# Stick-breaking attention: float32r high and low halves for the suffix-sum and column-sum matmuls, with the tensor, vector and GPSIMD loops reordered to match

A Trainium2 kernel in raw Bass, reviewed for correctness before it was run.

## The reference

~~~python
import math
import jax, jax.numpy as jnp
from jax import lax
import numpy as np
D_MODEL = 1024
BATCH = 1
SEQ = 1024
DEPTH = 2
DEC_BATCH = 1
DEC_SEQ = 32
PAST_LEN = 512
CHUNK = 64
QBLK = 128
PLE_DIM = 256
ROPE_THETA = 500000.0
EPS = 1e-6
NEG_INF = -1e30
A_HEADS = 8
A_DH = 64
A_WIDTH = A_HEADS * 2 * A_DH
A_ROT = A_DH // 4
B_HEADS = 16
B_DH = 64
B_WIDTH = B_HEADS * B_DH
N_A = (DEPTH + 1) // 2
N_B = DEPTH // 2
kernel_name = 'hybrid_diffattn_stickbreak_stream_step'
def _rmsnorm(x, g):
    xf = x.astype(jnp.float32)
    y = xf * lax.rsqrt(jnp.mean(xf * xf, axis=-1, keepdims=True) + EPS)
    return (y * g.astype(jnp.float32)).astype(x.dtype)
def _rope(x, pos):
    half = A_ROT // 2
    inv = ROPE_THETA ** (-jnp.arange(half, dtype=jnp.float32) * 2.0 / A_ROT)
    ang = pos.astype(jnp.float32)[:, None] * inv[None, :]
    shape = (1, x.shape[1]) + (1,) * (x.ndim - 3) + (half,)
    c = jnp.cos(ang).reshape(shape)
    s = jnp.sin(ang).reshape(shape)
    xf = x.astype(jnp.float32)
    x1 = xf[..., :half]
    x2 = xf[..., half:A_ROT]
    out = jnp.concatenate([x1 * c - x2 * s, x2 * c + x1 * s, xf[..., A_ROT:]], axis=-1)
    return out.astype(x.dtype)
def _sweep(block_fn, q, q_pos):
    b, t = q.shape[:2]
    if t <= QBLK:
        return block_fn(q, q_pos)
    nb = t // QBLK
    qb = jnp.moveaxis(q.reshape((b, nb, QBLK) + q.shape[2:]), 1, 0)
    pb = q_pos.reshape(nb, QBLK)
    ob = lax.map(lambda a: block_fn(a[0], a[1]), (qb, pb))
    return jnp.moveaxis(ob, 0, 1).reshape((b, t) + ob.shape[3:])
def _with_past(new, past, pos):
    if past is None:
        return new, pos
    k_pos = jnp.concatenate([jnp.arange(past.shape[1], dtype=jnp.int32), pos])
    return jnp.concatenate([past.astype(new.dtype), new], axis=1), k_pos
def _diff_attn(h, pos, w_in, lq1, lk1, lq2, lk2, sub_g, w_out, lam_init, k_past, v_past):
    b, t, _ = h.shape
    q, k, v, g = jnp.split(h @ w_in, 4, axis=-1)
    q = _rope(q.reshape(b, t, A_HEADS, 2, A_DH), pos)
    k = _rope(k.reshape(b, t, A_HEADS, 2, A_DH), pos)
    v = v.reshape(b, t, A_HEADS, 2 * A_DH)
    k_all, k_pos = _with_past(k, k_past, pos)
    v_all, _ = _with_past(v, v_past, pos)
    f32 = jnp.float32
    lam = (jnp.exp(jnp.sum(lq1.astype(f32) * lk1.astype(f32)))
           - jnp.exp(jnp.sum(lq2.astype(f32) * lk2.astype(f32))) + lam_init)
    kf = k_all.astype(f32)
    vf = v_all.astype(f32)
    k_chunk = k_pos // CHUNK
    def block(qb, qpb):
        s = jnp.einsum('bqhcd,bkhcd->bhcqk', qb.astype(f32), kf) * (A_DH ** -0.5)
        mask = k_chunk[None, :] <= (qpb // CHUNK)[:, None]
        pr = jax.nn.softmax(jnp.where(mask, s, NEG_INF), axis=-1)
        w = pr[:, :, 0] - lam * pr[:, :, 1]
        return jnp.einsum('bhqk,bkhe->bqhe', w, vf)
    o = _sweep(block, q, pos)
    o = _rmsnorm(o, sub_g) * (1.0 - lam_init)
    o = o.reshape(b, t, A_WIDTH).astype(h.dtype) * jax.nn.silu(g)
    return o @ w_out, k, v
def _stick_breaking(h, pos, w_in, w_out, k_past, v_past):
    b, t, _ = h.shape
    q, k, v, g = jnp.split(h @ w_in, 4, axis=-1)
    q = q.reshape(b, t, B_HEADS, B_DH)
    k = k.reshape(b, t, B_HEADS, B_DH)
    v = v.reshape(b, t, B_HEADS, B_DH)
    k_all, k_pos = _with_past(k, k_past, pos)
    v_all, _ = _with_past(v, v_past, pos)
    f32 = jnp.float32
    kf = k_all.astype(f32)
    vf = v_all.astype(f32)
    def block(qb, qpb):
        z = jnp.einsum('bqhd,bkhd->bhqk', qb.astype(f32), kf) * (B_DH ** -0.5)
        valid = k_pos[None, :] < qpb[:, None]
        log_keep = jnp.where(valid, jax.nn.log_sigmoid(-z), 0.0)
        after = lax.cumsum(log_keep, axis=3, reverse=True) - log_keep
        a = jnp.where(valid, jnp.exp(jax.nn.log_sigmoid(z) + after), 0.0)
        return jnp.einsum('bhqk,bkhd->bqhd', a, vf)
    o = _sweep(block, q, pos)
    o = o.reshape(b, t, B_WIDTH).astype(h.dtype) * jax.nn.silu(g)
    return o @ w_out, k, v
def _trunk(x, p, pos, a_norm_g, a_w_in, a_lam_q1, a_lam_k1, a_lam_q2, a_lam_k2, a_subln_g, a_w_out,
           b_norm_g, b_w_in, b_w_out, ple_w_proj, ple_w_gate, final_norm_g,
           a_k_past, a_v_past, b_k_past, b_v_past):
    ak, av, bk, bv = [], [], [], []
    for i in range(DEPTH):
        j = i // 2
        if i % 2 == 0:
            lam_init = 0.8 - 0.6 * math.exp(-0.3 * i)
            y, k, v = _diff_attn(_rmsnorm(x, a_norm_g[j]), pos, a_w_in[j], a_lam_q1[j], a_lam_k1[j],
                                 a_lam_q2[j], a_lam_k2[j], a_subln_g[j], a_w_out[j], lam_init,
                                 None if a_k_past is None else a_k_past[j],
                                 None if a_v_past is None else a_v_past[j])
            ak.append(k)
            av.append(v)
        else:
            y, k, v = _stick_breaking(_rmsnorm(x, b_norm_g[j]), pos, b_w_in[j], b_w_out[j],
                                      None if b_k_past is None else b_k_past[j],
                                      None if b_v_past is None else b_v_past[j])
            bk.append(k)
            bv.append(v)
        x = x + y
        x = x + jax.nn.sigmoid(x @ ple_w_gate[i]) * (p[i] @ ple_w_proj[i])
    return _rmsnorm(x, final_norm_g), jnp.stack(ak), jnp.stack(av), jnp.stack(bk), jnp.stack(bv)
def setup_inputs(seed: int = 0) -> dict:
    key = jax.random.key(seed)
    ks = jax.random.split(key, 24)
    f32 = jnp.float32
    def nrm(k, shape, scale=1.0):
        return jax.random.normal(k, shape, f32) * scale
    return {
        'x_prompt': nrm(ks[0], (BATCH, SEQ, D_MODEL)),
        'x_sample': nrm(ks[1], (DEC_BATCH, DEC_SEQ, D_MODEL)),
        'cache_a_k': nrm(ks[2], (N_A, DEC_BATCH, PAST_LEN, A_HEADS, 2, A_DH)),
        'cache_a_v': nrm(ks[3], (N_A, DEC_BATCH, PAST_LEN, A_HEADS, 2 * A_DH)),
        'cache_b_k': nrm(ks[4], (N_B, DEC_BATCH, PAST_LEN, B_HEADS, B_DH)),
        'cache_b_v': nrm(ks[5], (N_B, DEC_BATCH, PAST_LEN, B_HEADS, B_DH)),
        'p_prompt': nrm(ks[6], (DEPTH, BATCH, SEQ, PLE_DIM)),
        'p_sample': nrm(ks[7], (DEPTH, DEC_BATCH, DEC_SEQ, PLE_DIM)),
        'a_norm_g': 1.0 + nrm(ks[8], (N_A, D_MODEL), 0.02),
        'a_w_in': nrm(ks[9], (N_A, D_MODEL, 4 * A_WIDTH), D_MODEL ** -0.5),
        'a_lam_q1': nrm(ks[10], (N_A, A_DH), 0.1),
        'a_lam_k1': nrm(ks[11], (N_A, A_DH), 0.1),
        'a_lam_q2': nrm(ks[12], (N_A, A_DH), 0.1),
        'a_lam_k2': nrm(ks[13], (N_A, A_DH), 0.1),
        'a_subln_g': 1.0 + nrm(ks[14], (N_A, 2 * A_DH), 0.02),
        'a_w_out': nrm(ks[15], (N_A, A_WIDTH, D_MODEL), A_WIDTH ** -0.5),
        'b_norm_g': 1.0 + nrm(ks[16], (N_B, D_MODEL), 0.02),
        'b_w_in': nrm(ks[17], (N_B, D_MODEL, 4 * B_WIDTH), D_MODEL ** -0.5),
        'b_w_out': nrm(ks[18], (N_B, B_WIDTH, D_MODEL), B_WIDTH ** -0.5),
        'ple_w_proj': nrm(ks[19], (DEPTH, PLE_DIM, D_MODEL), PLE_DIM ** -0.5),
        'ple_w_gate': nrm(ks[20], (DEPTH, D_MODEL, D_MODEL), D_MODEL ** -0.5),
        'final_norm_g': 1.0 + nrm(ks[21], (D_MODEL,), 0.02),
    }
def reference(x_prompt, x_sample, cache_a_k, cache_a_v, cache_b_k, cache_b_v, p_prompt, p_sample,
              a_norm_g, a_w_in, a_lam_q1, a_lam_k1, a_lam_q2, a_lam_k2, a_subln_g, a_w_out,
              b_norm_g, b_w_in, b_w_out, ple_w_proj, ple_w_gate, final_norm_g):
    pos_p = jnp.arange(x_prompt.shape[1], dtype=jnp.int32)
    pos_s = cache_a_k.shape[2] + jnp.arange(x_sample.shape[1], dtype=jnp.int32)
    y_prompt, ak_p, av_p, bk_p, bv_p = _trunk(
        x_prompt, p_prompt, pos_p, a_norm_g, a_w_in, a_lam_q1, a_lam_k1, a_lam_q2, a_lam_k2,
        a_subln_g, a_w_out, b_norm_g, b_w_in, b_w_out, ple_w_proj, ple_w_gate, final_norm_g,
        None, None, None, None)
    y_sample, ak_s, av_s, bk_s, bv_s = _trunk(
        x_sample, p_sample, pos_s, a_norm_g, a_w_in, a_lam_q1, a_lam_k1, a_lam_q2, a_lam_k2,
        a_subln_g, a_w_out, b_norm_g, b_w_in, b_w_out, ple_w_proj, ple_w_gate, final_norm_g,
        cache_a_k, cache_a_v, cache_b_k, cache_b_v)
    return (y_prompt, y_sample, ak_p, av_p, bk_p, bv_p, ak_s, av_s, bk_s, bv_s)
_drawn_inputs = setup_inputs
def setup_inputs(seed=0):
    import zlib
    import numpy as np
    out = dict(_drawn_inputs(seed))
    spreads = {}
    factors = {'a_norm_g': 2.985,
     'a_lam_q1': 8.0,
     'a_subln_g': 7.198,
     'b_norm_g': 8.066,
     'final_norm_g': 7.545,
     'cache_a_v': 2.882,
     'cache_b_k': 2.742,
     'a_lam_q2': 3.006}
    for name, (base, spread) in spreads.items():
        noise = np.random.default_rng([zlib.crc32(name.encode()), seed]).standard_normal(out[name].shape)
        drawn = base * np.exp(spread * noise) if base else spread * noise
        out[name] = __import__('jax').numpy.asarray(drawn.astype(out[name].dtype))
    for name, factor in factors.items():
        out[name] = (out[name] * factor).astype(out[name].dtype)
    return out
~~~

## The kernel before

This version passed the check below.

Parts that the change does not touch are left out, as marked.

~~~python
import math
from contextlib import ExitStack
import numpy as np
import concourse.bass as bass
from concourse import mybir
F32 = mybir.dt.float32
F32R = mybir.dt.float32r
ACT = mybir.ActivationFunctionType
ALU = mybir.AluOpType
AX = mybir.AxisListType
P = 128
D = 1024
KT = D // P
SEQ, DEC, PAST = 1024, 32, 512
ROWS = SEQ + DEC
NT = SEQ // P
PADDED = SEQ + P
GROUPS = D // P
DH = 64
STAGES = 4
PB = PAST // P
PLE = 256
PT = PLE // P
CHUNK = 64
EPS = 1e-6
QC = 512
NEG = -1e30
SOFT_MAX = 40.0
TURN_BANKS = 3
CHUNKS = [(0, QC), (QC, QC), (SEQ, DEC)]
GC = ROWS // 3
GATES = [(c * GC, GC) for c in range(3)]
GATED = (2, 3, 3)
TILES = [(t, P) for t in range(NT)] + [(NT, DEC)]
OUT_SLOTS = STAGES * QC // D
CREDIT = 1
# ... lines 37 to 48 left out
def semaphores(nc, ctx, name, per):
    made = {x: nc.alloc_semaphore(f"{name}_{x}") for x in per}
# ... lines 51 to 66 left out
def norm_phase(nc, top, name, x_in, gain, ident, h, w_in, stage):
    with ExitStack() as ctx:
        sb = lambda n, s, dt=F32: ctx.enter_context(nc.sbuf_tensor(f"{name}_{n}", s, dt))
# ... lines 70 to 76 left out
        ps = ctx.enter_context(nc.psum_tensor(f"{name}_ps", [P, 2, KT, P], F32))
        per = {"gain": 16, "x_even": 16, "x_odd": 16, "sum": 2, "log": 2, "rstd": 2, "h": 2,
            "turned": 2, "high": 2, "low": 2, "staged": 16, "fill": 1}
        S = semaphores(nc, ctx, name, per)
# ... lines 81 to 153 left out
def attention_layer(nc, top, name, h, w_in, k_past, v_past, k_out, v_out, o_dram, w_out, consts, stage, core):
    ident = consts["ident"]
    with ExitStack() as ctx:
        sb = lambda n, s, dt=F32: ctx.enter_context(nc.sbuf_tensor(f"{name}_{n}", s, dt))
        pb = lambda n, s: ctx.enter_context(nc.psum_tensor(f"{name}_{n}", s, F32))
# ... lines 159 to 178 left out
        S = semaphores(nc, ctx, name, table)
        rows_ready = core.ROWS
        B = dict(tok=tok, qk=qk, kpt=kpt, vp=vp, gate=gate, gtmp=gtmp, o=o, pj=pj, acc=acc, sc=sc,
# ... lines 182 to 305 left out
        def _(dve):
# ... lines 307 to 317 left out
            def body(r, more):
# ... lines 319 to 343 left out
                def next_weights(k):
                    if more:
                        split_w_low(dve, r + 1, k)
                    else:
                        dve.wait_ge(S["out_high"], k + 1 + 1)
                        dve.tensor_tensor(out_weights(h, 1, k), out_raw(k), out_weights(h, 0, k).bitcast(F32),
                                          ALU.subtract).then_inc(S["out_low"], 1)
                core.vector(dve, at, S, B, next_weights, (gate_clamp, gate_soft))
            groups(dve, body)
        @block.gpsimd
        def _(pool):
            pool.wait_ge(S["fill"], 1 + 1)
            def body(r, more):
                at = Count(table, r)
                def gate_product(c):
                    c0, cn = GATES[c]
                    g = gate[:, c0:c0 + cn]
                    pool.wait_ge(S["g_sig"], at.next("g_sig"))
                    pool.tensor_tensor(g, g, gtmp[:, c % 2, 0:cn], ALU.mult).then_inc(S["g_done"], 1)
                core.gpsimd(pool, at, S, B, gate_product)
            groups(pool, body)
        @block.tensor
        def _(pe):
            pe.wait_ge(S["fill"], 1 + 1)
            def body(r, more):
                at = Count(table, r)
                pe.wait_ge(S["w_low"], at.all("w_low"))
                pe.wait_ge(S[core.PJ_LEFT], at.before(core.PJ_LEFT))
                def project(t, n):
                    pe.wait_ge(S["tok_ready"], at.nth("tok_ready", t - 1))
# ... lines 374 to 378 left out
                def turn(n):
                    if n == 0:
                        pe.wait_ge(S["o_ready"], at.before("o_ready"))
                    if n >= TURN_BANKS:
                        pe.wait_ge(S["turned_low"], at.nth("turned_low", n - TURN_BANKS + 1))
# ... lines 384 to 401 left out
                def gate_project(c):
                    c0, cn = GATES[c]
                    if c == 0:
                        pe.wait_ge(S[core.G_LEFT], at.before(core.G_LEFT))
                    else:
                        core.gate_free(pe, at, S, c)
# ... lines 408 to 418 left out
class DifferentialAttention:
    UNITS = [(qb * P, P, (qb + 1) * P) for qb in range(NT)] + [(SEQ, DEC, PAST + DEC)]
    CHUNK_END = {3: 0, 7: 1, 8: 2}
    GATE_AT = (0, 3, 4)
    ROWS, PJ_LEFT, G_LEFT = "rope", "moved", "rstd"
    GATE_BANK, STORED, PV = (2, 2, 2), (0, 1, 2), 3
    TABLE = dict(rope=9, pool_link=9, scores=18, neg_max=18, probs=18, weights=9, w_turned=14, moved=14,
# ... lines 426 to 454 left out
    def var_bank(c, B):
        return B["sc"][:, 1, :] if c == 2 else B["pj"][:, 2, :]
    def gpsimd(self, pool, at, S, B, gate_product):
        tok, ra = B["tok"], B["ra"]
        for t, n in TILES:
            pool.wait_ge(S["tok_ready"], at.next("tok_ready"))
            pool.wait_ge(S["rope"], at.nth("rope", t))
            x = tok[0:n, t, 0:2 * P].rearrange("p (c d) -> p c d", d=DH)
            xc, xs = ra[0:n, 0], ra[0:n, 1]
            pool.tensor_tensor(xc, x[:, :, 0:16], self.cos[0:n, t], ALU.mult)
            pool.tensor_tensor(xs, x[:, :, 0:16], self.sin[0:n, t], ALU.mult).then_inc(S["pool_link"], 1)
            pool.wait_ge(S["pool_link"], at.next("pool_link"))
            pool.tensor_tensor(x[:, :, 0:8], xc[:, :, 0:8], xs[:, :, 8:16], ALU.subtract)
            pool.tensor_tensor(x[:, :, 8:16], xc[:, :, 8:16], xs[:, :, 0:8], ALU.add).then_inc(S["rope"], 1)
        for c in range(3):
            gate_product(c)
    def tensor(self, pe, at, S, B, gate_project):
        sc, pj, acc, wt, p = B["sc"], B["pj"], B["acc"], B["wt"], B["p"]
        ring = [0]
        def score(u, c):
# ... lines 475 to 479 left out
            else:
                pe.wait_ge(S["probs"], at.before("probs"))
                pe.wait_ge(S["turned_low"], at.nth("turned_low", NT + 1 if u else 1))
            if n < P:
# ... lines 484 to 492 left out
        def turn_weights(u):
            q0, n, nk = self.UNITS[u]
            pe.wait_ge(S["weights"], at.nth("weights", u + 1))
            for k0, nb, rows in self.groups_of(u):
# ... lines 497 to 505 left out
                ring[0] += 1
        def values(c):
            c0, cn = CHUNKS[c]
            if c == 0:
                pe.wait_ge(S["turned_low"], at.all("turned_low"))
                pe.wait_ge(S["o_ready"], at.before("o_ready"))
            elif c == 1:
                pe.wait_ge(S["o_ready"], at.nth("o_ready", 1))
            else:
                pe.wait_ge(S["probs"], at.all("probs"))
            pe.wait_ge(S["moved"], at.nth("moved", sum(len(self.groups_of(u)) for u in range({0: 4, 1: 8, 2: 9}[c]))))
            out = self.sums_bank(c, B)
            if c == 2:
# ... lines 519 to 529 left out
        def variance(c):
# ... lines 531 to 536 left out
            pe.matmul(self.var_bank(c, B)[:, 0:cn], B["mean"][:, :], B["gtmp"][:, c % 2, 0:cn], start=True,
                      stop=True).then_inc(S["var"], 1)
        for u in range(NT + 1):
            for c in range(2):
# ... lines 541 to 555 left out
    def scalar(self, act, at, S, B, next_weights, gate):
# ... lines 557 to 559 left out
        def probs(u, c):
            q0, n, nk = self.UNITS[u]
            if u >= 3:
                act.wait_ge(S["w_turned"], at.nth("w_turned", sum(len(self.groups_of(x)) for x in range(u - 2))))
            act.wait_ge(S["neg_max"], at.next("neg_max"))
            act.activation(p[c][u % (3 - c)][0:n, 0:nk], self.scores_of(u, c, B),
                                  ACT.Exp, bias=B["nm"][0:n, u % 2, c:c + 1],
                                  accum_out=B["sums"][0:n, u % 2, c:c + 1]).then_inc(S["probs"], 1)
        def move(u):
            q0, n, nk = self.UNITS[u]
# ... lines 570 to 572 left out
            for k0, nb, rows in self.groups_of(u):
                act.wait_ge(S["w_turned"], at.next("w_turned"))
                bank = B["pj"][0:rows, ring[0] % 2, 0:nb * n].rearrange("p (b n) -> p b n", n=n)
                out = B["wt_sample"][0:rows, k0:k0 + nb, :] if u == NT else wt[0:rows, k0:k0 + nb, off:off + n]
                act.activation(out, bank, ACT.Copy).then_inc(S["moved"], 1)
                ring[0] += 1
        def square(c):
# ... lines 580 to 583 left out
        def norm(c):
            c0, cn = CHUNKS[c]
            act.wait_ge(S["var"], at.next("var"))
            act.wait_ge(S[f"o_stored{c}"], at.before(f"o_stored{c}"))
            r = B["o"][:, c0:c0 + cn]
            act.activation(r, self.var_bank(c, B)[:, 0:cn], ACT.Ln, bias=B["eps"][:, 0:1]).then_inc(S["log"], 1)
            act.wait_ge(S["log"], at.next("log"))
            act.activation(r, r, ACT.Exp, scale=-0.5).then_inc(S["rstd"], 1)
        for u in range(NT + 1):
            if u == NT:
# ... lines 594 to 620 left out
    def vector(self, dve, at, S, B, next_weights, gate):
        sc, p, mx, nm, sums = B["sc"], B["p"], B["mx"], B["nm"], B["sums"]
        def maxima(u, c):
# ... lines 624 to 630 left out
            dve.wait_ge(S["dve_link"], at.next("dve_link"))
            dve.tensor_scalar(nm[0:n, u % 2, c:c + 1], mx[0:n, u % 2, c:c + 1], -1.0, None, ALU.mult).then_inc(S["neg_max"], 1)
        def combine(u):
            q0, n, nk = self.UNITS[u]
# ... lines 635 to 638 left out
            dve.wait_ge(S["dve_link"], at.next("dve_link"))
            dve.tensor_scalar(s[:, 1:2], s[:, 1:2], self.neg_lam[0:n, 0:1], None, ALU.mult).then_inc(S["dve_link"], 1)
            dve.wait_ge(S["dve_link"], at.next("dve_link"))
            dve.tensor_scalar(b, b, s[:, 1:2], None, ALU.mult).then_inc(S["dve_link"], 1)
            dve.wait_ge(S["dve_link"], at.next("dve_link"))
            dve.scalar_tensor_tensor(out=a, in0=a, scalar=s[:, 0:1], in1=b, op0=ALU.mult, op1=ALU.add).then_inc(S["weights"], 1)
        def finish(c):
            c0, cn = CHUNKS[c]
            out = B["o"][:, c0:c0 + cn]
            dve.wait_ge(S["rstd"], at.next("rstd"))
            dve.wait_ge(S["g_done"], at.nth("g_done", GATED[c]))
            dve.tensor_tensor(out, self.sums_bank(c, B)[:, 0:cn], out, ALU.mult).then_inc(S["dve_link"], 1)
            dve.wait_ge(S["dve_link"], at.next("dve_link"))
            dve.scalar_tensor_tensor(out=out, in0=out, scalar=self.gain[:, 0:1],
                                            in1=B["gate"][:, c0:c0 + cn], op0=ALU.mult, op1=ALU.mult).then_inc(S["o_ready"], 1)
        gate_clamp, gate_soft = gate
        for u in range(NT + 1):
# ... lines 656 to 675 left out
        finish(2)
class StickBreaking:
    UNITS = ([(0, b, hd) for b in range(4) for hd in range(2)] + [(2, 0, 0)]
             + [(1, b, hd) for b in range(8) for hd in range(2)])
    N = len(UNITS)
    PAIRS = [(0, b) for b in range(4)] + [(2, 0)] + [(1, b) for b in range(8)]
    NP = len(PAIRS)
    BANKS = 3
    WEIGHTS_AT = range(3, 11)
    SB = PB + 1
    SN = SB * DEC
    ROWS, PJ_LEFT, G_LEFT = "tok_ready", "pv", "keep"
    GATE_BANK, STORED, PV = (2, 1, 0), (0, 2, 1), 13
    CARRIED = sum(c < 2 and b > 0 for c, b in PAIRS)
    DIAG = sum(c < 2 and b >= 4 * c for c, b, _ in UNITS)
    TABLE = dict(z=N, clamped=N, exp=N, log=N, soft=N, after=N, a=N, sums=CARRIED, keep=CARRIED, scaled=CARRIED,
                 added=NP - 1, dve_link=DIAG + 5)
    def __init__(self, masks):
        self.masks = masks
    def memory(self, sb):
        return dict(m=[sb(f"m{i}", [P, QC]) for i in range(3)], s=[sb(f"s{i}", [P, QC]) for i in range(4)],
                    a=[sb(f"a{i}", [P, QC]) for i in range(4)], keep=[sb(f"keep{i}", [P, QC]) for i in range(2)],
                    rs=sb("rs", [P, 2, PB, DEC]), hide=sb("hide", [P, P], F32R),
                    unit=sb("unit", [P, P], F32R))
    def prepare(self, dve, B):
        dve.tensor_scalar(B["hide"][:, :], self.masks["strict"][:, :], -1.0, -NEG, ALU.add, ALU.mult)
        dve.tensor_copy(B["unit"][:, :], B["ident"][:, :])
    @staticmethod
    def gate_free(pe, at, S, c):
        pe.wait_ge(S["tok_ready"], at.nth("tok_ready", NT - 1 + c))
    def units(self, i):
        c, b = self.PAIRS[i]
        return [s for s, x in enumerate(self.UNITS) if x[0:2] == (c, b)]
    def pair(self, s):
        return self.PAIRS.index(self.UNITS[s][0:2])
    def through(self, i):
        return self.units(i)[-1] + 1
    def carried(self, i):
        return sum(c < 2 and b > 0 for c, b in self.PAIRS[0:i + 1])
    def added(self, i):
        return sum(c < 2 for c, b in self.PAIRS[0:i + 1])
    def span(self, c, b):
        q = max(0, b * P - c * QC)
        return q, QC - q, b >= 4 * c
    def views(self, s, B):
        c, b, hd = self.UNITS[s]
        if c == 2:
            first = 2 * (self.pair(s) % self.BANKS)
            wide = lambda x: x[:, 0:2 * self.SN].rearrange("p (h n) -> p h n", h=2)
            return B["sc"][:, first:first + 2, 0:self.SN], wide(B["m"][s % 3]), wide(B["s"][s % 4]), wide(B["a"][s % 4])
        q = self.span(c, b)[0]
        return tuple(x[:, q:] for x in (self.bank(s, B), B["m"][s % 3], B["s"][s % 4], B["a"][s % 4]))
    def bank(self, s, B):
        slot = 2 * (self.pair(s) % self.BANKS) + self.UNITS[s][2]
        return B["sc"][:, slot, :] if slot < 4 else B["pj"][:, slot - 4, :]
    def tensor(self, pe, at, S, B, gate_project):
        sc, acc, qk = B["sc"], B["acc"], B["qk"]
        tri, ones = self.masks["neg_tri"], self.masks["neg_ones"]
        def scores(i):
            c, b = self.PAIRS[i]
            q = 0 if c == 2 else self.span(c, b)[0]
            if i >= self.BANKS:
                pe.wait_ge(S["a"], at.nth("a", self.through(i - self.BANKS)))
            else:
                pe.wait_ge(S["a"], at.before("a"))
            if i == 0:
                pe.wait_ge(S["turned_low"], at.nth("turned_low", NT + 1))
            if i == 2:
                pe.wait_ge(S["g_raw"], at.all("g_raw"))
            if c == 2:
                pe.wait_ge(S["turned_low"], at.all("turned_low"))
# ... lines 747 to 754 left out
                return
            high, low = qk
            for n, (x, y) in enumerate(((high, high), (low, high), (high, low))):
                for s in self.units(i):
                    hd = self.UNITS[s][2]
                    f = slice(hd * DH, (hd + 1) * DH)
                    last = pe.matmul(self.bank(s, B)[:, q:], x[f, 1, b * P:(b + 1) * P],
                                     y[f, 0, c * QC + q:(c + 1) * QC], start=n == 0, stop=n == 2,
                                     skip_group_check=True)
                    if n == 2:
                        last.then_inc(S["z"], 1)
        def after(s):
            c, b, hd = self.UNITS[s]
            slot, _, sp, _ = self.views(s, B)
            add = dict(start=False, stop=True, skip_group_check=True)
            pe.wait_ge(S["soft"], at.nth("soft", s + 1))
            if c == 2:
                for hd in range(2):
                    pe.matmul(slot[:, hd, PB * DEC:], B["unit"][:, :], B["hide"][:, 0:DEC], **add)
                    pe.matmul(slot[:, hd, 0:PB * DEC], ones[:, :], B["rs"][:, hd].rearrange("p b n -> p (b n)"), **add)
                    last = pe.matmul(slot[:, hd, :], tri[:, :], sp[:, hd, :], **add)
            else:
                if self.span(c, b)[2]:
                    pe.matmul(slot[:, 0:P], B["unit"][:, :], B["hide"][:, :], **add)
                last = pe.matmul(slot, tri[:, :], sp, **add)
            last.then_inc(S["after"], 1)
        def column_sums(i):
            c, b = self.PAIRS[i]
            n = self.carried(i)
            if n == 1:
                pe.wait_ge(S["g_raw"], at.nth("g_raw", 1))
            else:
                pe.wait_ge(S["keep"], at.nth("keep", n - 1))
            q = self.span(c, b)[0]
            for s in self.units(i):
                hd = self.UNITS[s][2]
                last = pe.matmul(B["pj"][hd * DH:(hd + 1) * DH, 2, q:], ones[:, 0:DH], self.views(s, B)[2],
                                 start=True, stop=True, skip_group_check=True)
            last.then_inc(S["sums"], 1)
        def values(i):
            c, b = self.PAIRS[i]
            pe.wait_ge(S["a"], at.nth("a", self.through(i)))
            if i == 0:
                pe.wait_ge(S["turned_low"], at.all("turned_low"))
                pe.wait_ge(S["o_ready"], at.before("o_ready"))
            elif self.PAIRS[i - 1][0] == 2:
                pe.wait_ge(S["o_ready"], at.nth("o_ready", 2))
            else:
                pe.wait_ge(S["added"], at.nth("added", self.added(i - 1)))
            if c == 2:
                a = B["a"][self.units(i)[0] % 4]
                for b in range(self.SB):
                    for hd in range(2):
                        f = slice(hd * DH, (hd + 1) * DH)
                        v = B["vp"][:, b, f] if b < PB else B["tok"][:, NT, 2 * P + hd * DH:2 * P + (hd + 1) * DH]
                        col = hd * self.SN + b * DEC
                        last = pe.matmul(acc[f, 0:DEC], v, a[:, col:col + DEC], start=b == 0,
                                         stop=b == PB, skip_group_check=True)
            else:
                q = self.span(c, b)[0]
                for s in self.units(i):
                    hd = self.UNITS[s][2]
                    last = pe.matmul(acc[hd * DH:(hd + 1) * DH, q:], B["tok"][:, b, 2 * P + hd * DH:2 * P + (hd + 1) * DH],
                                     B["a"][s % 4][:, q:], start=True, stop=True, skip_group_check=True)
            last.then_inc(S["pv"], 1)
        gate_project(1)
        gate_project(2)
        for i in range(self.NP + 2):
            if i < self.NP:
                scores(i)
            if 1 <= i <= self.NP:
                for s in self.units(i - 1):
                    after(s)
                if 0 < self.PAIRS[i - 1][1]:
                    column_sums(i - 1)
            if i >= 2:
                values(i - 2)
    def scalar(self, act, at, S, B, next_weights, gate):
        gate_raw, gate_log, gate_sigmoid = gate
        def exp(s):
            m = self.views(s, B)[1]
            act.wait_ge(S["clamped"], at.next("clamped"))
            act.activation(m, m, ACT.Exp).then_inc(S["exp"], 1)
        def log(s):
            m = self.views(s, B)[1]
            act.wait_ge(S["exp"], at.next("exp"))
            act.activation(m, m, ACT.Ln, bias=1.0).then_inc(S["log"], 1)
        def weights(s):
            slot, _, _, a = self.views(s, B)
            act.wait_ge(S["after"], at.next("after"))
            if s >= 4:
                act.wait_ge(S["pv"], at.nth("pv", self.pair(s - 4) + 1))
            act.activation(a, slot, ACT.Exp).then_inc(S["a"], 1)
        def keep(i):
            n = self.carried(i)
            q = self.span(*self.PAIRS[i])[0]
            act.wait_ge(S["sums"], at.next("sums"))
            if n > 2:
                act.wait_ge(S["scaled"], at.nth("scaled", n - 2))
            else:
                act.wait_ge(S["scaled"], at.before("scaled"))
            act.activation(B["keep"][n % 2][:, q:], B["pj"][:, 2, q:], ACT.Exp).then_inc(S["keep"], 1)
        gate_log(0)
        gate_sigmoid(0)
# ... lines 859 to 879 left out
    def vector(self, dve, at, S, B, next_weights, gate):
        strict, strict_sample = self.masks["strict"], self.masks["strict_sample"]
        gate_clamp, gate_soft = gate
        o, acc = B["o"], B["acc"]
        def clamp(s):
            slot, m, _, _ = self.views(s, B)
            dve.wait_ge(S["z"], at.next("z"))
            if s >= 3:
                dve.wait_ge(S["soft"], at.nth("soft", s - 2))
            else:
                dve.wait_ge(S["soft"], at.before("soft"))
            dve.tensor_scalar(m, slot, SOFT_MAX, None, ALU.min).then_inc(S["clamped"], 1)
        def softplus(s):
            c, b, _ = self.UNITS[s]
            slot, m, sp, _ = self.views(s, B)
            dve.wait_ge(S["log"], at.next("log"))
            if s >= 4:
                dve.wait_ge(S["after"], at.nth("after", s - 3))
                dve.wait_ge(S["sums"], at.nth("sums", self.carried(self.pair(s - 4))))
            else:
                dve.wait_ge(S["after"], at.before("after"))
                dve.wait_ge(S["sums"], at.before("sums"))
            ins = dve.tensor_tensor(sp, slot, m, ALU.max)
            if c < 2 and not self.span(c, b)[2]:
                ins.then_inc(S["soft"], 1)
            elif c < 2:
                ins.then_inc(S["dve_link"], 1)
                dve.wait_ge(S["dve_link"], at.next("dve_link"))
                dve.tensor_tensor(sp[:, 0:P], sp[:, 0:P], strict[:, :], ALU.mult).then_inc(S["soft"], 1)
            else:
                ins.then_inc(S["dve_link"], 1)
                dve.wait_ge(S["dve_link"], at.next("dve_link"))
                new = sp[:, :, PB * DEC:]
                dve.tensor_tensor(new, new, strict_sample[:, :, :], ALU.mult).then_inc(S["dve_link"], 1)
                dve.wait_ge(S["dve_link"], at.next("dve_link"))
                rs = B["rs"]
                dve.tensor_copy(rs[:, :, PB - 1, :], new).then_inc(S["dve_link"], 1)
                dve.wait_ge(S["dve_link"], at.next("dve_link"))
                for b in reversed(range(PB - 1)):
                    ins = dve.tensor_tensor(rs[:, :, b, :], rs[:, :, b + 1, :], sp[:, :, (b + 1) * DEC:(b + 2) * DEC],
                                            ALU.add)
                    if b:
                        ins.then_inc(S["dve_link"], 1)
                        dve.wait_ge(S["dve_link"], at.next("dve_link"))
                    else:
                        ins.then_inc(S["soft"], 1)
        def add(i):
            c, b = self.PAIRS[i]
            c0, cn = CHUNKS[c]
            dve.wait_ge(S["pv"], at.next("pv"))
            gated = B["gate"][:, c0:c0 + cn]
            if c == 2:
                dve.wait_ge(S["g_done"], at.nth("g_done", GATED[c]))
                dve.wait_ge(S[f"o_stored{c}"], at.before(f"o_stored{c}"))
                dve.tensor_tensor(o[:, c0:], acc[:, 0:cn], gated, ALU.mult).then_inc(S["o_ready"], 1)
                return
            q = self.span(c, b)[0]
            if b == 0:
                dve.wait_ge(S[f"o_stored{c}"], at.before(f"o_stored{c}"))
                dve.tensor_copy(o[:, c0:c0 + cn], acc[:, :]).then_inc(S["added"], 1)
                return
            dve.wait_ge(S["scaled"], at.next("scaled"))
            out = o[:, c0 + q:c0 + cn]
            dve.tensor_tensor(out, acc[:, q:], out, ALU.add).then_inc(S["added"], 1)
            if b == 4 * c + 3:
                dve.wait_ge(S["added"], at.nth("added", self.added(i)))
                dve.wait_ge(S["g_done"], at.nth("g_done", GATED[c]))
                out = o[:, c0:c0 + cn]
                dve.tensor_tensor(out, out, gated, ALU.mult).then_inc(S["o_ready"], 1)
        gate_clamp(0)
        gate_soft(0)
        gate_clamp(1)
        gate_soft(1)
        gate_clamp(2)
        for i in range(self.NP + 2):
            if i < self.NP:
                for s in self.units(i):
                    clamp(s)
                for s in self.units(i):
                    softplus(s)
            if i == 0:
                gate_soft(2)
            if i >= 2:
                add(i - 2)
            if i in self.WEIGHTS_AT:
                next_weights(self.WEIGHTS_AT.index(i))
    def gpsimd(self, pool, at, S, B, gate_product):
        for c in range(3):
            gate_product(c)
        for i, (c, b) in enumerate(self.PAIRS):
            if b > 0:
                c0, cn = CHUNKS[c]
                q = self.span(c, b)[0]
                n = self.carried(i)
                pool.wait_ge(S["keep"], at.nth("keep", n))
                pool.wait_ge(S["added"], at.nth("added", self.added(i - 1)))
                out = B["o"][:, c0 + q:c0 + cn]
                pool.tensor_tensor(out, out, B["keep"][n % 2][:, q:], ALU.mult).then_inc(S["scaled"], 1)
def mix_phase(nc, top, name, x_in, x_out, o_dram, p_in, w_gate, w_proj, ident, h,
              final_gain=None):
    with ExitStack() as ctx:
        sb = lambda n, s, dt=F32: ctx.enter_context(nc.sbuf_tensor(f"{name}_{n}", s, dt))
        pb = lambda n, s: ctx.enter_context(nc.psum_tensor(f"{name}_{n}", s, F32))
        NW = PT + KT
        TILE_0_AT = 3
        w = [sb("w_high", [P, NW, D], F32R), sb("w_low", [P, NW, D], F32R)]
        stage = sb("stage", [P, 2, D])
        xt, x1, xo, sig = sb("xt", [P, D]), sb("x1", [P, D]), sb("xo", [P, D]), sb("sig", [P, D])
        pt = sb("pt", [P, PLE])
        if final_gain is not None:
            gb, yo = sb("gb", [P, D]), sb("yo", [P, D])
            ss, rstd, eps = sb("ss", [P, 1]), sb("rstd", [P, 1]), sb("eps", [P, 1])
        ot = sb("ot", [P, KT, P])
# ... lines 993 to 1002 left out
        S = semaphores(nc, ctx, name, per)
# ... lines 1004 to 1043 left out
        def _(act):
# ... lines 1045 to 1050 left out
            def sigmoid(t, n):
                v = sig[0:n, :]
                act.wait_ge(S["clamped"], done("clamped", t))
                act.activation(v, v, ACT.Exp, scale=-1.0).then_inc(S["exp"], 1)
                act.wait_ge(S["exp"], done("exp", t))
                act.activation(v, v, ACT.Ln, bias=1.0).then_inc(S["log"], 1)
                act.wait_ge(S["soft"], done("soft", t))
                act.activation(v, v, ACT.Exp, scale=-1.0).then_inc(S["sig"], 1)
            def send(t, n):
                act.wait_ge(S["x_out"], done("x_out", t))
                act.dma_start(x_out[bass.ds(t * P, n), :], xo[0:n, :]).then_inc(S["stored"], 16)
            def statistics(t, n):
                act.wait_ge(S["x_out"], done("x_out", t))
                act.wait_ge(S["stored"], done("stored", t - 1))
                act.activation(yo[0:n, :], xo[0:n, :], ACT.Square, accum_out=ss[0:n, :]).then_inc(S["sum"], 1)
                act.wait_ge(S["sum"], done("sum", t))
                act.activation(ss[0:n, :], ss[0:n, :], ACT.Ln, scale=1.0 / D,
                               bias=eps[0:n, 0:1]).then_inc(S["square_log"], 1)
                act.wait_ge(S["square_log"], done("square_log", t))
                act.activation(rstd[0:n, :], ss[0:n, :], ACT.Exp, scale=-0.5).then_inc(S["rstd"], 1)
            def send_normed(t, n):
                act.wait_ge(S["normed"], done("normed", t))
                act.dma_start(x_out[bass.ds(t * P, n), :], yo[0:n, :]).then_inc(S["stored"], 16)
            def tile(t, n, first=False, last=False):
                if not last:
                    o_high(t + 1, DEC if isinstance(t, int) and t == NT - 1 else P)
# ... lines 1077 to 1111 left out
        def _(dve):
# ... lines 1113 to 1116 left out
            def o_low(t, n):
                dve.wait_ge(S["o_high"], done("o_high", t))
                dve.tensor_tensor(os_[1][:, :, 0:n], ot[:, :, 0:n], os_[0][:, :, 0:n].bitcast(F32),
                                  ALU.subtract).then_inc(S["o_low"], 1)
            def residual(t, n):
                dve.wait_ge(S["y"], done("y", t))
                dve.wait_ge(S["x_loaded"], done("x_loaded", t))
                dve.wait_ge(S["copied"], done("copied", t - 1))
                dve.tensor_tensor(x1[0:n, :], xt[0:n, :], flat(y, n), ALU.add).then_inc(S["x1"], 1)
            def finish(t, n):
                at = Count(per, t)
                v = sig[0:n, :]
                dve.wait_ge(S["mixed"], done("mixed", t))
                dve.wait_ge(S["x_out"], done("x_out", t - 1))
                dve.tensor_scalar(v, flat(gt, n), -SOFT_MAX, None, ALU.max).then_inc(S["clamped"], 1)
                dve.wait_ge(S["log"], done("log", t))
                dve.scalar_tensor_tensor(out=v, in0=flat(gt, n), scalar=-1.0, in1=v, op0=ALU.mult,
                                         op1=ALU.max).then_inc(S["soft"], 1)
                dve.wait_ge(S["sig"], done("sig", t))
                dve.tensor_tensor(v, flat(pp, n), v, ALU.mult).then_inc(S["link"], 1)
                dve.wait_ge(S["link"], at.next("link"))
                dve.wait_ge(S["copied"], done("copied", t))
                dve.tensor_tensor(xo[0:n, :], xo[0:n, :], v, ALU.add).then_inc(S["x_out"], 1)
                if final_gain is not None:
                    dve.wait_ge(S["rstd"], done("rstd", t))
                    dve.wait_ge(S["gain"], 16 + 1)
                    dve.scalar_tensor_tensor(out=yo[0:n, :], in0=xo[0:n, :], scalar=rstd[0:n, 0:1], in1=gb[0:n, :],
                                             op0=ALU.mult, op1=ALU.mult).then_inc(S["normed"], 1)
            def x_low(t, n):
                dve.wait_ge(S["p_high"], done("p_high", t))
                dve.tensor_tensor(ps_[1][:, :, 0:n], y[:, 0, 0:2 * P].rearrange("p (k n) -> p k n", n=P)[:, :, 0:n],
                                  ps_[0][:, :, 0:n].bitcast(F32), ALU.subtract).then_inc(S["p_low"], 1)
                dve.wait_ge(S["x_high"], done("x_high", t))
                dve.tensor_tensor(xs[1][:, :, 0:n], xtr[:, :, :].rearrange("p a (k n) -> p (a k) n", n=P)[:, :, 0:n],
                                  xs[0][:, :, 0:n].bitcast(F32), ALU.subtract).then_inc(S["x_low"], 1)
            def tile(t, n, first=False, last=False):
                residual(t, n)
                if not last:
# ... lines 1155 to 1159 left out
            for k in range(NW):
                dve.wait_ge(S["w_high"], k + 1 + 1)
                dve.tensor_tensor(w[1][:, k, :], stage[:, k % 2, :], w[0][:, k, :].bitcast(F32),
                                  ALU.subtract).then_inc(S["w_low"], 1)
                if k == TILE_0_AT:
                    tile(0, P, first=True)
# ... lines 1166 to 1171 left out
        def _(pe):
# ... lines 1173 to 1183 left out
            def out_product(t, n):
                pe.wait_ge(S["o_low"], done("o_low", t))
                pe.wait_ge(S["p_low"], done("p_low", t - 1))
                product(y, n, os_, lambda part, k: out_weights(h, part, k), KT).then_inc(S["y"], 1)
            def mix(t, n, first=False):
                pe.wait_ge(S["x_low"], done("x_low", t))
                pe.wait_ge(S["x_out"], done("x_out", t - 1))
                product(pp, n, ps_, w_proj_block, PT, 0 if first else None)
                product(gt, n, xs, w_gate_block, KT, PT if first else None).then_inc(S["mixed"], 1)
            def turn(t, n):
                pe.wait_ge(S["x1"], done("x1", t))
# ... lines 1195 to 1215 left out
def start_phase(nc, top, tables, lams, sub_gain, neg_lam, gain):
    lam_init = 0.8 - 0.6 * math.exp(-0.3 * 0)
    with ExitStack() as ctx:
        sb = lambda n, s: ctx.enter_context(nc.sbuf_tensor(f"lam_{n}", s, F32))
        rows, prod, dots = sb("rows", [P, 4, DH]), sb("prod", [P, 2, DH]), sb("dots", [P, 2])
        loaded, step, es, placed = (top.enter_context(nc.semaphore(f"lam_{n}"))
# ... lines 1222 to 1224 left out
        def _(sp):
            for n, row in enumerate(lams):
                sp.dma_start(rows[:, n, :], row.to_broadcast([P, DH])).then_inc(loaded, 16)
            sp.dma_start(gain[:, :], sub_gain.rearrange("o p -> p o")).then_inc(loaded, 16)
            for dst, src in tables:
# ... lines 1230 to 1237 left out
        def _(dve):
            dve.wait_ge(loaded, 80)
            dve.tensor_scalar(gain[:, :], gain[:, :], 1.0 - lam_init, None, ALU.mult)
            dve.tensor_tensor(prod[:, :, :], rows[:, 0::2, :], rows[:, 1::2, :], ALU.mult).then_inc(step, 1)
            dve.wait_ge(step, 1)
            dve.reduce_sum(dots[:, :], prod[:, :, :], AX.X).then_inc(step, 1)
            dve.wait_ge(es, 1)
            dve.tensor_scalar(neg_lam[:, :], dots[:, 1:2], dots[:, 0:1], -lam_init, ALU.subtract, ALU.add)
def build(nc, A, out):
    y, ak, av, bk, bv = out
    top = ExitStack()
    with top:
        internal = lambda n, s: nc.dram_tensor(n, s, F32, kind="Internal").ap()
        x_mid = internal("x_mid", (ROWS, D))
        o_dram = internal("o_t", (GROUPS, P, ROWS))
        ident = top.enter_context(nc.sbuf_tensor("ident", [P, P], F32))
        masks = {n: top.enter_context(nc.sbuf_tensor(n, s, F32)) for n, s in
                 (("neg_tri", [P, P]), ("neg_ones", [P, P]), ("strict", [P, P]), ("strict_sample", [P, 2, DEC]))}
        h = [top.enter_context(nc.sbuf_tensor(f"h_{n}", [P, KT, ROWS], F32R)) for n in ("high", "low")]
        with ExitStack() as a:
            sb = lambda n, s: a.enter_context(nc.sbuf_tensor(n, s, F32))
# ... lines 1259 to 1270 left out
        with ExitStack() as b:
            stage = b.enter_context(nc.sbuf_tensor("stage_b", [P, STAGES, QC], F32))
# ... lines 1273 to 1277 left out
def constants():
# ... lines 1279 to 1284 left out
    wide = lambda a: np.ascontiguousarray(
        np.tile(a.astype(np.float32), (1, 8)).reshape(NT + 1, P, 4, 16).transpose(1, 0, 2, 3))
    i = np.arange(P)
    strict = (i[:, None] < i[None, :]).astype(np.float32)
    return {"c_cos": wide(np.cos(ang)), "c_sin": wide(np.sin(ang)), "c_ident": np.eye(P, dtype=np.float32),
            "c_neg_tri": -(i[:, None] >= i[None, :]).astype(np.float32),
            "c_neg_ones": np.full((P, P), -1.0, np.float32), "c_strict": strict,
            "c_strict_sample": np.ascontiguousarray(np.tile(strict[:, None, :DEC], (1, 2, 1)))}
def kernel(**inputs):
# ... lines 1294 to 1311 left out
    A = {k: nc.dram_tensor(f"in_{k}", v.shape, F32, kind="ExternalInput").ap() for k, v in arrays.items()}
    names = ["y", "ak", "av", "bk", "bv"]
    out = [nc.dram_tensor(f"out_{n}", (ROWS, D), F32, kind="ExternalOutput").ap() for n in names]
# ... lines 1315 to 1324 left out
~~~

## The change

For c < 2, the suffix sums and the carried column sums of the softplus values move from plain fp32 matmuls to float32r matmuls. VectorE rounds each of these softplus tiles to a high half and GPSIMD subtracts to get the low half, and TensorE accumulates both halves against exact 0/-1 matrices `tri` and `half`. The fp32 softplus tile is then free as soon as the low half exists, so three `s` buffers suffice beside four high/low pairs. TensorE does the value product of pair i-2 ahead of the suffix sums of pair i-1, and adds the diagonal mask ahead of its wait for the low half, so that the split is hidden behind other work.

~~~diff
--- before.py
+++ after.py
@@ -687,20 +687,27 @@
     ROWS, PJ_LEFT, G_LEFT = "tok_ready", "pv", "keep"
     GATE_BANK, STORED, PV = (2, 1, 0), (0, 2, 1), 13
     CARRIED = sum(c < 2 and b > 0 for c, b in PAIRS)
     DIAG = sum(c < 2 and b >= 4 * c for c, b, _ in UNITS)
-    TABLE = dict(z=N, clamped=N, exp=N, log=N, soft=N, after=N, a=N, sums=CARRIED, keep=CARRIED, scaled=CARRIED,
+    TABLE = dict(z=N, clamped=N, exp=N, log=N, soft=N, high=N - 1, low=N - 1, after=N, a=N, sums=CARRIED, keep=CARRIED, scaled=CARRIED,
                  added=NP - 1, dve_link=DIAG + 5)
     def __init__(self, masks):
         self.masks = masks
     def memory(self, sb):
-        return dict(m=[sb(f"m{i}", [P, QC]) for i in range(3)], s=[sb(f"s{i}", [P, QC]) for i in range(4)],
+        return dict(m=[sb(f"m{i}", [P, QC]) for i in range(3)], s=[sb(f"s{i}", [P, QC]) for i in range(3)],
+                    sh=[sb(f"s_high{i}", [P, QC], F32R) for i in range(4)],
+                    sl=[sb(f"s_low{i}", [P, QC], F32R) for i in range(4)],
+                    tri=sb("tri", [P, P], F32R), half=sb("half", [P, 2, P], F32R),
                     a=[sb(f"a{i}", [P, QC]) for i in range(4)], keep=[sb(f"keep{i}", [P, QC]) for i in range(2)],
                     rs=sb("rs", [P, 2, PB, DEC]), hide=sb("hide", [P, P], F32R),
                     unit=sb("unit", [P, P], F32R))
     def prepare(self, dve, B):
         dve.tensor_scalar(B["hide"][:, :], self.masks["strict"][:, :], -1.0, -NEG, ALU.add, ALU.mult)
         dve.tensor_copy(B["unit"][:, :], B["ident"][:, :])
+        dve.tensor_copy(B["tri"][:, :], self.masks["neg_tri"][:, :])
+        dve.memset(B["half"][:, :, :].bitcast(F32), 0.0)
+        dve.memset(B["half"][:, 0, 0:DH].bitcast(F32), -1.0)
+        dve.memset(B["half"][:, 1, DH:].bitcast(F32), -1.0)
     @staticmethod
     def gate_free(pe, at, S, c):
         pe.wait_ge(S["tok_ready"], at.nth("tok_ready", NT - 1 + c))
     def units(self, i):
@@ -721,14 +728,20 @@
         c, b, hd = self.UNITS[s]
         if c == 2:
             first = 2 * (self.pair(s) % self.BANKS)
             wide = lambda x: x[:, 0:2 * self.SN].rearrange("p (h n) -> p h n", h=2)
-            return B["sc"][:, first:first + 2, 0:self.SN], wide(B["m"][s % 3]), wide(B["s"][s % 4]), wide(B["a"][s % 4])
+            return B["sc"][:, first:first + 2, 0:self.SN], wide(B["m"][s % 3]), wide(B["s"][s % 3]), wide(B["a"][s % 4])
         q = self.span(c, b)[0]
-        return tuple(x[:, q:] for x in (self.bank(s, B), B["m"][s % 3], B["s"][s % 4], B["a"][s % 4]))
+        return tuple(x[:, q:] for x in (self.bank(s, B), B["m"][s % 3], B["s"][s % 3], B["a"][s % 4]))
     def bank(self, s, B):
         slot = 2 * (self.pair(s) % self.BANKS) + self.UNITS[s][2]
         return B["sc"][:, slot, :] if slot < 4 else B["pj"][:, slot - 4, :]
+    def split_before(self, s):
+        return sum(x[0] < 2 for x in self.UNITS[0:s])
+    def halves(self, s, B):
+        q = self.span(*self.UNITS[s][0:2])[0]
+        n = self.split_before(s)
+        return B["sh"][n % 4][:, q:], B["sl"][n % 4][:, q:]
     def tensor(self, pe, at, S, B, gate_project):
         sc, acc, qk = B["sc"], B["acc"], B["qk"]
         tri, ones = self.masks["neg_tri"], self.masks["neg_ones"]
         def scores(i):
@@ -766,18 +779,20 @@
         def after(s):
             c, b, hd = self.UNITS[s]
             slot, _, sp, _ = self.views(s, B)
             add = dict(start=False, stop=True, skip_group_check=True)
-            pe.wait_ge(S["soft"], at.nth("soft", s + 1))
             if c == 2:
+                pe.wait_ge(S["soft"], at.nth("soft", s + 1))
                 for hd in range(2):
                     pe.matmul(slot[:, hd, PB * DEC:], B["unit"][:, :], B["hide"][:, 0:DEC], **add)
                     pe.matmul(slot[:, hd, 0:PB * DEC], ones[:, :], B["rs"][:, hd].rearrange("p b n -> p (b n)"), **add)
                     last = pe.matmul(slot[:, hd, :], tri[:, :], sp[:, hd, :], **add)
             else:
                 if self.span(c, b)[2]:
                     pe.matmul(slot[:, 0:P], B["unit"][:, :], B["hide"][:, :], **add)
-                last = pe.matmul(slot, tri[:, :], sp, **add)
+                pe.wait_ge(S["low"], at.nth("low", self.split_before(s) + 1))
+                for part in self.halves(s, B):
+                    last = pe.matmul(slot, B["tri"][:, :], part, **add)
             last.then_inc(S["after"], 1)
         def column_sums(i):
             c, b = self.PAIRS[i]
             n = self.carried(i)
@@ -785,12 +800,11 @@
                 pe.wait_ge(S["g_raw"], at.nth("g_raw", 1))
             else:
                 pe.wait_ge(S["keep"], at.nth("keep", n - 1))
             q = self.span(c, b)[0]
-            for s in self.units(i):
-                hd = self.UNITS[s][2]
-                last = pe.matmul(B["pj"][hd * DH:(hd + 1) * DH, 2, q:], ones[:, 0:DH], self.views(s, B)[2],
-                                 start=True, stop=True, skip_group_check=True)
+            for hd, s in enumerate(self.units(i)):
+                for k, part in enumerate(self.halves(s, B)):
+                    last = pe.matmul(B["pj"][:, 2, q:], B["half"][:, hd, :], part, start=hd + k == 0, stop=hd + k == 2)
             last.then_inc(S["sums"], 1)
         def values(i):
             c, b = self.PAIRS[i]
             pe.wait_ge(S["a"], at.nth("a", self.through(i)))
@@ -821,15 +835,15 @@
         gate_project(2)
         for i in range(self.NP + 2):
             if i < self.NP:
                 scores(i)
+            if i >= 2:
+                values(i - 2)
             if 1 <= i <= self.NP:
                 for s in self.units(i - 1):
                     after(s)
                 if 0 < self.PAIRS[i - 1][1]:
                     column_sums(i - 1)
-            if i >= 2:
-                values(i - 2)
     def scalar(self, act, at, S, B, next_weights, gate):
         gate_raw, gate_log, gate_sigmoid = gate
         def exp(s):
             m = self.views(s, B)[1]
@@ -892,14 +906,13 @@
         def softplus(s):
             c, b, _ = self.UNITS[s]
             slot, m, sp, _ = self.views(s, B)
             dve.wait_ge(S["log"], at.next("log"))
-            if s >= 4:
-                dve.wait_ge(S["after"], at.nth("after", s - 3))
-                dve.wait_ge(S["sums"], at.nth("sums", self.carried(self.pair(s - 4))))
+            if s >= 3:
+                dve.wait_ge(S["low"], at.nth("low", self.split_before(s - 2)))
             else:
+                dve.wait_ge(S["low"], at.before("low"))
                 dve.wait_ge(S["after"], at.before("after"))
-                dve.wait_ge(S["sums"], at.before("sums"))
             ins = dve.tensor_tensor(sp, slot, m, ALU.max)
             if c < 2 and not self.span(c, b)[2]:
                 ins.then_inc(S["soft"], 1)
             elif c < 2:
@@ -922,8 +935,19 @@
                         ins.then_inc(S["dve_link"], 1)
                         dve.wait_ge(S["dve_link"], at.next("dve_link"))
                     else:
                         ins.then_inc(S["soft"], 1)
+        def high(s):
+            n = self.split_before(s)
+            if n >= 4:
+                old = [x for x in range(s) if self.UNITS[x][0] < 2][n - 4]
+                dve.wait_ge(S["after"], at.nth("after", old + 1))
+                dve.wait_ge(S["sums"], at.nth("sums", self.carried(self.pair(old))))
+            else:
+                dve.wait_ge(S["after"], at.before("after"))
+                dve.wait_ge(S["sums"], at.before("sums"))
+            dve.wait_ge(S["soft"], at.nth("soft", s + 1))
+            dve.tensor_copy(self.halves(s, B)[0], self.views(s, B)[2]).then_inc(S["high"], 1)
         def add(i):
             c, b = self.PAIRS[i]
             c0, cn = CHUNKS[c]
             dve.wait_ge(S["pv"], at.next("pv"))
@@ -956,26 +980,39 @@
                 for s in self.units(i):
                     clamp(s)
                 for s in self.units(i):
                     softplus(s)
+                    if self.UNITS[s][0] < 2:
+                        high(s)
             if i == 0:
                 gate_soft(2)
             if i >= 2:
                 add(i - 2)
             if i in self.WEIGHTS_AT:
                 next_weights(self.WEIGHTS_AT.index(i))
     def gpsimd(self, pool, at, S, B, gate_product):
+        def low(i):
+            for s in self.units(i):
+                high, out = self.halves(s, B)
+                pool.wait_ge(S["high"], at.next("high"))
+                pool.tensor_tensor(out, self.views(s, B)[2], high.bitcast(F32), ALU.subtract).then_inc(S["low"], 1)
+        def scale(i):
+            c, b = self.PAIRS[i]
+            c0, cn = CHUNKS[c]
+            q = self.span(c, b)[0]
+            n = self.carried(i)
+            pool.wait_ge(S["keep"], at.nth("keep", n))
+            pool.wait_ge(S["added"], at.nth("added", self.added(i - 1)))
+            out = B["o"][:, c0 + q:c0 + cn]
+            pool.tensor_tensor(out, out, B["keep"][n % 2][:, q:], ALU.mult).then_inc(S["scaled"], 1)
         for c in range(3):
             gate_product(c)
-        for i, (c, b) in enumerate(self.PAIRS):
-            if b > 0:
-                c0, cn = CHUNKS[c]
-                q = self.span(c, b)[0]
-                n = self.carried(i)
-                pool.wait_ge(S["keep"], at.nth("keep", n))
-                pool.wait_ge(S["added"], at.nth("added", self.added(i - 1)))
-                out = B["o"][:, c0 + q:c0 + cn]
-                pool.tensor_tensor(out, out, B["keep"][n % 2][:, q:], ALU.mult).then_inc(S["scaled"], 1)
+        for i in range(self.NP):
+            if self.PAIRS[i][0] < 2:
+                low(i)
+            if i > 0 and self.PAIRS[i - 1][1] > 0:
+                scale(i - 1)
+        scale(self.NP - 1)
 def mix_phase(nc, top, name, x_in, x_out, o_dram, p_in, w_gate, w_proj, ident, h,
               final_gain=None):
     with ExitStack() as ctx:
         sb = lambda n, s, dt=F32: ctx.enter_context(nc.sbuf_tensor(f"{name}_{n}", s, dt))
~~~

## The check

The check is the build for the chip, then a run in the instruction-level simulator with its race detector on. The run must end, and the outputs must be finite and agree with the reference within bounds. The ways it can end:

A. it passes
B. a data race: two accesses to the same memory (SBUF, PSUM or DRAM) that nothing orders, a PSUM bank conflict among them
C. a semaphore race: a wait that different increments can meet, or an increment or clear that is not ordered with a wait and can change what the wait sees
D. deadlock or hang: instructions wait on each other for ever, whether the build finds the cycle, the simulator stops, or the run times out
E. NaN or inf turns up in an output or on the way
F. wrong values: finite, but they differ from the reference by more than the check allows
G. a read of memory that was never written or still holds another tile's data, or an access out of bounds
H. the build refuses the kernel: no space, an operand or instruction that the hardware rules do not allow, or a check of the builder such as low-precision accumulation
I. the chip stops the program with an error

## The review, before the run

Numbers used: UNITS has 25 entries (0–7 chunk 0, 8 the sample, 9–24 chunk 1), with 13 pairs. Split units number 24, so `high=N - 1` and `low=N - 1` are right.

**Score banks (least trusted).** DVE reads a unit's PSUM slot twice: `dve.tensor_scalar(m, slot, SOFT_MAX, ...)` in `clamp`, and `dve.tensor_tensor(sp, slot, m, ALU.max)` in `softplus`. TensorE then accumulates into the same slot in `after`.
- The old code waited on `soft` before any of those matmuls. The new code keeps that wait only for c == 2.
- For c < 2 the order is `pe.matmul(slot[:, 0:P], B["unit"]..., B["hide"]...)` first, then `pe.wait_ge(S["low"], ...)`. The mask write therefore needs some other wait that covers `softplus(s)`.
- From iteration 3 such a wait exists for the diagonal pairs. `values(i-2)` now precedes `after` and waits on `added`. DVE's `add(i-3)` follows the softplus of pair i-1 in DVE order.
- At i = 1 there is no `values` call. PE runs `scores(0)`, `scores(1)`, then the mask matmul of unit 0. `scores(1)` waits only `at.before("a")`, which belongs to the previous trip. Unit 0 is diagonal with q = 0, so PE writes `sc[:, 0, 0:128]` while `clamp(0)` and `softplus(0)` read `sc[:, 0, :]`. Nothing orders them.
- Unit 1 is covered. PE has waited for `low` of unit 0, which cannot arrive before `softplus(1)`: GPSIMD runs `gate_product(2)` before it, that waits for the `g_sig` of `gate_sigmoid(2)`, and this waits for DVE's `gate_soft(2)`, since DVE does softplus(0), high(0), softplus(1), high(1), gate_soft(2).
- At i = 2, `values(0)` takes its `i == 0` branch and waits on `a`, `turned_low` and old `o_ready`, none of which covers softplus of units 2 and 3.

The values might survive: the mask adds 0 or -1e30, and the masked softplus is multiplied by `strict`. The accesses are still unordered on one bank. The PSUM page of the Trainium skill says a TensorE write against a VectorE read in one bank and quadrant collides.

**`s` buffers, now three.** `softplus(s)` waits for `low` through unit s-3, and `low` follows `high`, so both readers are covered. Unit 11 reuses the sample's buffer and the `low` count does not cover `after(8)`. However, z(11) comes from `scores(6)`, which follows `after(8)` on PE, and `clamp(11)` waits for it. Safe.

**`sh` and `sl`, four each.** `high` finds the split unit four back and waits for its `after` and `sums`. `low` writes `sl` only after `high`, so it inherits both. The first four units wait for the whole previous trip. Safe.

**Column sums.** `hd + k` runs 0, 1, 1, 2: one start and one stop over all 128 partitions. `half[:, hd]` sends each head to its own 64 rows and adds zero to the other. `keep` still guards bank 2. Safe.

**Deadlock.** GPSIMD runs low(i), then scale(i-1). scale(i-1) needs `keep(i-1)` and `added` of pair i-2, both reachable without low(i+1). From i = 3 on, the new place of `values(i-2)` needs only `a(i-2)` and `add(i-3)`, which depend on earlier PE iterations; at i = 2, `values(0)` needs `a`, `turned_low` and old `o_ready`. No cycle found. Ten `scaled` increments remain, including the trailing `scale(self.NP - 1)`.

**Counts.** `soft` is still 25, `after` 25, `sums` 10 and `dve_link` 21.

**`prepare`.** The three memsets of `half` overlap on DVE with no wait between them. That is a smaller suspicion of the same kind if the detector judges same-engine writes. The `bitcast(F32)` stores of 0 and -1 are exact, but a builder rule on float32r producers could object.

**Space.** Net growth is 14 KiB for tiles plus 1.5 KiB for `tri` and `half` per partition. It looks tight but plausible; omitted allocations prevent an exact total.

**Numerics.** Two float32r parts against exact 0/-1 weights should stay close to fp32.

A 7%, B 83%, C 1%, D 2%, E 1%, F 1%, G 1%, H 4%, I 0%
Forecast: B

## The result

The version failed with a data race.

~~~text
RaceCondition: Single-core race (core 0)
WRITE(lb_half) without proper synchronization with prior op WRITE(lb_half) which is DVE instruction #1092, but this WRITE is only synchronized with DVE instructions through #1083.
Prior Instruction I-5557 : DVE Memset out=[dt.float32@lb_half_set:[[256, 128], [1, 256]]] mode=Const constant=0 
Current Instruction I-5558 : DVE Memset out=[dt.float32@lb_half_set:[[256, 128], [1, 64]]] mode=Const constant=3212836864 
~~~

## The repair

A later version passed the same check. Against the failing version:

~~~diff
--- before.py
+++ after.py
@@ -698,21 +698,22 @@
                     sl=[sb(f"s_low{i}", [P, QC], F32R) for i in range(4)],
                     tri=sb("tri", [P, P], F32R), half=sb("half", [P, 2, P], F32R),
                     a=[sb(f"a{i}", [P, QC]) for i in range(4)], keep=[sb(f"keep{i}", [P, QC]) for i in range(2)],
                     rs=sb("rs", [P, 2, PB, DEC]), hide=sb("hide", [P, P], F32R),
                     unit=sb("unit", [P, P], F32R))
     def prepare(self, dve, B):
         dve.tensor_scalar(B["hide"][:, :], self.masks["strict"][:, :], -1.0, -NEG, ALU.add, ALU.mult)
         dve.tensor_copy(B["unit"][:, :], B["ident"][:, :])
         dve.tensor_copy(B["tri"][:, :], self.masks["neg_tri"][:, :])
-        dve.memset(B["half"][:, :, :].bitcast(F32), 0.0)
-        dve.memset(B["half"][:, 0, 0:DH].bitcast(F32), -1.0)
-        dve.memset(B["half"][:, 1, DH:].bitcast(F32), -1.0)
+        for hd in range(2):
+            f = slice(hd * DH, (hd + 1) * DH)
+            dve.memset(B["half"][:, hd, f].bitcast(F32), -1.0)
+            dve.memset(B["half"][:, 1 - hd, f].bitcast(F32), 0.0)
     @staticmethod
     def gate_free(pe, at, S, c):
         pe.wait_ge(S["tok_ready"], at.nth("tok_ready", NT - 1 + c))
     def units(self, i):
         c, b = self.PAIRS[i]
         return [s for s, x in enumerate(self.UNITS) if x[0:2] == (c, b)]
     def pair(self, s):
         return self.PAIRS.index(self.UNITS[s][0:2])
     def through(self, i):
@@ -782,18 +783,19 @@
             add = dict(start=False, stop=True, skip_group_check=True)
             if c == 2:
                 pe.wait_ge(S["soft"], at.nth("soft", s + 1))
                 for hd in range(2):
                     pe.matmul(slot[:, hd, PB * DEC:], B["unit"][:, :], B["hide"][:, 0:DEC], **add)
                     pe.matmul(slot[:, hd, 0:PB * DEC], ones[:, :], B["rs"][:, hd].rearrange("p b n -> p (b n)"), **add)
                     last = pe.matmul(slot[:, hd, :], tri[:, :], sp[:, hd, :], **add)
             else:
                 if self.span(c, b)[2]:
+                    pe.wait_ge(S["soft"], at.nth("soft", s + 1))
                     pe.matmul(slot[:, 0:P], B["unit"][:, :], B["hide"][:, :], **add)
                 pe.wait_ge(S["low"], at.nth("low", self.split_before(s) + 1))
                 for part in self.halves(s, B):
                     last = pe.matmul(slot, B["tri"][:, :], part, **add)
             last.then_inc(S["after"], 1)
         def column_sums(i):
             c, b = self.PAIRS[i]
             n = self.carried(i)
             if n == 1:
~~~

## Which parts matter

Each of these was run through the same check:

- only the part of the repair at lines 707 to 709 (from `dve.memset(B["half"][:, :, :].bitcast(F32), 0.0)`) of the failing version: failed with a data race ("PsumBankConflict: PSUM bank conflict (core 0): DVE READ(lb_sc) and the earlier PE WRITE(lb_sc) both use PSUM bank 4, partitions 0-31, and nothing orders them: the earlier instruction is PE instruction #5169 and engine DVE is only synchronized with PE instructions through #5161. Two engines may not access one 2048-byte PSUM bank within the same 32-partition quadrant at the same time, reads included and whether or not their bytes overlap (here partitions 0-127 on PE and 0-127 on DVE): the bank is one single-ported RAM per partition and the hardware does no")
- only the part of the repair at lines 791 to 791 (from `pe.matmul(slot[:, 0:P], B["unit"][:, :], B["hide"][:, :], **add)`) of the failing version: failed with a data race, as before

## Why

The version carries two separate data races. The check stopped at the one it met first.

**The reported race is in `prepare`.** `dve.memset(B["half"][:, :, :].bitcast(F32), 0.0)` clears all 2 × 128 = 256 columns of `half` on every partition. Directly after it, `dve.memset(B["half"][:, 0, 0:DH].bitcast(F32), -1.0)` writes columns 0 to 63 again.

The message shows exactly this pair. The prior Memset covers `[1, 256]` with constant 0. The current one covers `[1, 64]` with constant 3212836864, which is 0xBF800000, the bits of -1.0.

Both run on DVE, and no increment and wait stand between them. The prior write is DVE instruction #1092, while the second is known to be ordered only after DVE instructions through #1083. The checker does not accept program order on DVE as showing that the first of these two memsets is complete. The third memset writes columns 192 to 255 over the same clear, so it has the same defect.

**The second race is in `after`.** For c < 2 the change moved the wait below the mask matmul. `pe.matmul(slot[:, 0:P], B["unit"][:, :], B["hide"][:, :], **add)` now comes first, and `pe.wait_ge(S["low"], ...)` follows.

DVE reads the same PSUM slot in `clamp` and `softplus`. At i = 1 PE runs `scores(1)` and then `after(0)`. `scores(1)` waits only on the previous trip's `a`. Nothing makes PE wait for unit 0's `softplus`, and nothing makes DVE wait for the mask.

The run with only the memset repair shows this race: DVE READ(lb_sc) against an earlier PE WRITE(lb_sc), both in bank 4. The message names the PE write as the earlier of the two.

PE instruction #5169 lies 8 past #5161. If only matmuls are counted, z of unit 0 is incremented on the fifth matmul of `scores(0)`. One more matmul, the six of `scores(1)` and the mask then make 8. That fits unit 0. The numbering of PE instructions and the base bank of `sc` are not shown, so the identification is not certain.

**The repair of `half`.** The loop writes four blocks of 64 columns: `half[:, hd, f]` gets -1.0 and `half[:, 1 - hd, f]` gets 0.0. Together they cover all 256 columns once, with the same contents as intended. No two writes overlap, so no order between them is needed. This removes the race itself.

**The repair of `after`.** `pe.wait_ge(S["soft"], at.nth("soft", s + 1))` before the mask holds PE until `softplus(s)` has finished. That is the last DVE read of the slot before PE adds to it. Off-diagonal units need nothing more, because `high` waits on `soft` and `low` waits on `high`. This too is a real ordering. The mask is no longer issued ahead of that unit's softplus.

**What the runs decide.** The memset part alone fails with the bank conflict. The wait alone fails "as before". Both together pass. Both parts are therefore needed. The earlier `values`, the three `s` buffers, the `sh`/`sl` rotation and the new GPSIMD order are unchanged by the repair and passed with it.

By the same count the DVE read is `clamp(0)`: before `softplus(0)`, DVE also runs `clamp(1)`, which waits for `z` of unit 1, one matmul later than #5161. This rests on the same unshown numbering. The evidence does not say whether either race alone would have changed an output.

## On a chip

The bank race can do harm: by the Trainium skill's PSUM page, a TensorE write and a VectorE read in one bank and quadrant at once raise `PSUM_COLLISION`, the run ends with status 1004, and the colliding reads mostly return wrong data. For the memsets, the skill's VectorE page measures stale data in a same-engine read directly after a write with no semaphore; nothing shown measures two overlapping writes. If the zero landed last, the affected columns of `half` would lose their -1 (not run).

## The review in hindsight

The forecast letter was right. The deciding step was to ask, for each iteration, which PE wait covers `softplus(s)` before the mask write: "At i = 1 there is no `values` call", and `scores(1)` "waits only `at.before("a")`". The run with only the memset repair confirmed a DVE-read against PE-write conflict on `lb_sc`, and the soft wait removed it.

The ranking had a flaw. The race that stopped the check was the one called "a smaller suspicion of the same kind if the detector judges same-engine writes". The condition was left open although the kernel itself points to an answer. `combine`, `finish` and the sample branch of `softplus` put `.then_inc(S["dve_link"], 1)` and `dve.wait_ge(S["dve_link"], ...)` between DVE instructions that touch the same bytes. In those places the later instruction reads what the earlier one wrote, so they do not prove the rule for two plain writes, but they show that there this file does not rely on DVE program order.

The review had already seen the overlap: `[:, :, :]` contains `[:, 0, 0:DH]` and `[:, 1, DH:]`, with no wait between. What it lacked was the weight to give that overlap. Setup code that runs before the main loops is also likely to be reported first.

## What to carry to other kernels

When a buffer is filled by a broad clear and then patched on the same engine, compare the ranges: overlapping writes with no semaphore between them failed this check, and disjoint writes covering the buffer passed. When an instruction is moved ahead of a wait, list every access that wait used to order, and test the first loop iterations, where waits inherited from later stages do not exist yet. In PSUM, compare whole banks per 32-partition quadrant, since reads by another engine count. The report here showed one of two races, so the remaining suspicions still need closing after it is repaired.
